# A change to a kernel

A Trainium2 kernel in Tile. Each change is traced through the code before it is run; then its result is given, and at the end why.

## The inputs

From the reference program:

~~~python
D_MODEL = 1024
BATCH = 1
SEQ = 1024
DEPTH = 1
PLE_DIM = 256
N_DIFF_HEADS = 8
DIFF_HEAD_DIM = 64
DIFF_V_DIM = 2 * DIFF_HEAD_DIM
N_RET_HEADS = 4
RET_KEY_DIM = 128
RET_VAL_DIM = 2 * RET_KEY_DIM
D_FF = 4 * D_MODEL
Q_BLOCK = 128
RET_CHUNK = 128
EPS = 1e-6
DIFF_QK_W = N_DIFF_HEADS * 2 * DIFF_HEAD_DIM
DIFF_V_W = N_DIFF_HEADS * DIFF_V_DIM
RET_QK_W = N_RET_HEADS * RET_KEY_DIM
RET_V_W = N_RET_HEADS * RET_VAL_DIM
IN_SPLITS = (DIFF_QK_W, DIFF_QK_W, DIFF_V_W,
             RET_QK_W, RET_QK_W, RET_V_W, RET_V_W,
             D_MODEL, D_MODEL)
D_IN = sum(IN_SPLITS)
kernel_name = "hybrid_diffattn_retention_gated_block"
_drawn_inputs = setup_inputs
def setup_inputs(seed: int = 0) -> dict:
    key = jax.random.key(seed)
    ks = jax.random.split(key, 24)
    f32 = jnp.float32
    nrm = lambda k, shape, s: (jax.random.normal(k, shape, f32) * s)
    gain = lambda k, shape: 1.0 + 0.02 * jax.random.normal(k, shape, f32)
    L = DEPTH
    return {
        "x": nrm(ks[0], (BATCH, SEQ, D_MODEL), 1.0),
        "p": nrm(ks[1], (DEPTH, BATCH, SEQ, PLE_DIM), 1.0),
        "g_mix": gain(ks[2], (L, D_MODEL)),
        "w_in": nrm(ks[3], (L, D_MODEL, D_IN), D_MODEL ** -0.5),
        "lam_q1": nrm(ks[4], (L, DIFF_HEAD_DIM), 0.1),
        "lam_k1": nrm(ks[5], (L, DIFF_HEAD_DIM), 0.1),
        "lam_q2": nrm(ks[6], (L, DIFF_HEAD_DIM), 0.1),
        "lam_k2": nrm(ks[7], (L, DIFF_HEAD_DIM), 0.1),
        "g_diff_sub": gain(ks[8], (L, DIFF_V_DIM)),
        "g_ret_sub": gain(ks[9], (L, N_RET_HEADS, RET_VAL_DIM)),
        "w_branch_diff": nrm(ks[10], (L, DIFF_V_W, D_MODEL), DIFF_V_W ** -0.5),
        "w_branch_ret": nrm(ks[11], (L, RET_V_W, D_MODEL), RET_V_W ** -0.5),
        "w_out": nrm(ks[12], (L, D_MODEL, D_MODEL), D_MODEL ** -0.5),
        "g_mlp": gain(ks[13], (L, D_MODEL)),
        "w_ff1": nrm(ks[14], (L, D_MODEL, D_FF), D_MODEL ** -0.5),
        "w_ff2": nrm(ks[15], (L, D_FF, D_MODEL), D_FF ** -0.5),
        "g_ple": gain(ks[16], (L, D_MODEL)),
        "w_ple_gate": nrm(ks[17], (L, D_MODEL, D_MODEL), D_MODEL ** -0.5),
        "w_ple": nrm(ks[18], (L, PLE_DIM, D_MODEL), PLE_DIM ** -0.5),
        "g_final": gain(ks[19], (D_MODEL,)),
    }
def setup_inputs(seed=0):
    import zlib
    import numpy as np
    out = dict(_drawn_inputs(seed))
    spreads = {}
    factors = {'g_mix': 2.93,
     'lam_k1': 4.391,
     'lam_q2': 4.605,
     'g_diff_sub': 178.721,
     'g_ret_sub': 75.953,
     'g_mlp': 10.022,
     'g_ple': 200.0,
     'g_final': 22.994,
     'p': 8.0,
     'w_ple_gate': 8.0,
     'w_ple': 8.0}
    for name, (base, spread) in spreads.items():
        noise = np.random.default_rng([zlib.crc32(name.encode()), seed]).standard_normal(out[name].shape)
        drawn = base * np.exp(spread * noise) if base else spread * noise
        out[name] = __import__('jax').numpy.asarray(drawn.astype(out[name].dtype))
    for name, factor in factors.items():
        out[name] = (out[name] * factor).astype(out[name].dtype)
    return out
~~~

## The kernel

This version passes the check below. Parts that the changes do not touch are left out, as marked.

~~~python
import math
from contextlib import ExitStack
import numpy as np
import concourse.bass as bass
import concourse.tile as tile
from concourse import mybir
from concourse._compat import with_exitstack
F32 = mybir.dt.float32
F32R = mybir.dt.float32r
AF = mybir.ActivationFunctionType
ALU = mybir.AluOpType
AX = mybir.AxisListType
PSUM = bass.MemoryType.PSUM
DRAM = bass.MemoryType.DRAM
P = 128
S = 1024
D = 1024
KT = D // P
ST = S // P
HALF = 512
HA = 8
HR = 4
DV = 256
DFF = 4096
DPLE = 256
EPS = 1e-6
LAM_INIT = 0.8 - 0.6 * math.exp(0.0)
C_QA, C_KA, C_VA, C_QR, C_KR, C_VR, C_GR, C_GA, C_GG = (
# ... lines 29 to 34 stand in the diff
    ret = np.zeros((P, HR, 3, P), np.float64)
    for h in range(HR):
        g = GAMMA[h]
        ret[:, h, 0, :] = (g ** (pos + 1.0))[None, :]
# ... lines 39 to 45 stand in the diff
        "alibi": np.ascontiguousarray(alibi.astype(np.float32)),
    }
@with_exitstack
def block_kernel(ctx: ExitStack, tc: tile.TileContext, t):
    nc = tc.nc
    count = [0]
    def uid(s):
        count[0] += 1
        return f"{s}_{count[0]}"
    big = ctx.enter_context(tc.tile_pool(name="big", bufs=1))
    small = ctx.enter_context(tc.tile_pool(name="small", bufs=1))
    pp = ctx.enter_context(tc.tile_pool(name="pp", bufs=2, space=PSUM))
    dram = ctx.enter_context(tc.tile_pool(name="dram", bufs=1, space=DRAM))
    def slot(tag, dt=F32, shape=(P, 2048), bufs=1):
        return big.tile(list(shape), dt, name=uid(tag), tag=tag, bufs=bufs)
    BANKS = {"mm": 2, "qk": 3, "sm": 2, "po": 1}
    def bank(tag="mm"):
        return pp.tile([P, HALF], F32, name=uid(tag), tag=tag, bufs=BANKS[tag])
    yr_d = dram.tile([P, KT, S], F32, name="yr_d")
    ya_d = dram.tile([P, KT, S], F32, name="ya_d")
    gt_d = dram.tile([P, 16, S], F32, name="gt_d")
    ident = small.tile([P, P], F32, name="ident")
    eps = small.tile([P, 1], F32, name="eps")
    mhalf = small.tile([P, 8], F32, name="mhalf")
    ones = small.tile([P, P], F32R, name="ones")
    gmlp = small.tile([P, KT], F32, name="gmlp")
    gple = small.tile([P, KT], F32, name="gple")
    gret = small.tile([P, KT], F32, name="gret")
    gdif = small.tile([P, 1], F32, name="gdif")
    lam2 = small.tile([P, 4], F32, name="lam2")
    neglam = small.tile([P, 1], F32, name="neglam")
    def stat(n=1):
        return small.tile([P, 8], F32, name=uid("stat"), tag="stat", bufs=16)[:, 0:n]
    def split(src, hi, lo, scale=None):
        if scale is None:
            nc.scalar.copy(out=hi, in_=src)
            nc.vector.tensor_tensor(out=lo, in0=src, in1=hi.bitcast(F32), op=ALU.subtract)
        else:
# ... lines 84 to 120 stand in the diff
        it = iter(tags)
        for half in range(2):
            row = []
            for quad in range(2):
                hi = slot(next(it), F32R).rearrange("p (k s) -> p k s", k=4)
                lo = slot(next(it), F32R).rearrange("p (k s) -> p k s", k=4)
                row.append((hi, lo))
            out.append(row)
        return out
    def act_at(act, half, kt):
        hi, lo = act[half][kt // 4]
        return hi[:, kt % 4, :], lo[:, kt % 4, :]
    def t_steps(act, half, wh, wl, evac):
        ps = bank()
        for kt in range(KT):
            ah, al = act_at(act, half, kt)
            nc.tensor.matmul(out=ps, lhsT=wh(kt), rhs=ah, start=(kt == 0), stop=False)
            nc.tensor.matmul(out=ps, lhsT=wh(kt), rhs=al, start=False, stop=False)
            nc.tensor.matmul(out=ps, lhsT=wl(kt), rhs=ah, start=False, stop=(kt == KT - 1))
            if kt == KT - 1:
                evac(ps)
            if kt % 2:
                yield
    def n_steps(act, st, wh, wl, ps):
        half, o = st // 4, (st % 4) * P
        for kt in range(KT):
            ah, al = act_at(act, half, kt)
            ah, al = ah[:, o:o + P], al[:, o:o + P]
            nc.tensor.matmul(out=ps, lhsT=ah, rhs=wh(kt), start=(kt == 0), stop=False)
            nc.tensor.matmul(out=ps, lhsT=ah, rhs=wl(kt), start=False, stop=False)
            nc.tensor.matmul(out=ps, lhsT=al, rhs=wh(kt), start=False, stop=(kt == KT - 1))
            if kt % 4 == 3:
                yield
    def run(steps):
        for _ in steps:
            pass
    queue = []
    def fill(n):
        while n > 0 and queue:
            try:
                next(queue[0])
                n -= 1
            except StopIteration:
                queue.pop(0)
    def drain():
        fill(1 << 30)
    def rstd_of(ss, n):
        w = ss.shape[1]
        ms = stat(w)
        nc.vector.tensor_scalar(out=ms, in0=ss, scalar1=1.0 / n, scalar2=EPS, op0=ALU.mult, op1=ALU.add)
        r = stat(w)
        nc.gpsimd.tensor_tensor(out=r, in0=ms, in1=mhalf[:, 0:w], op=ALU.pow)
        return r
    def norm_rows(x, xn):
        ss = stat()
        nc.scalar.activation(out=xn, in_=x, func=AF.Square, accum_out=ss)
        r = rstd_of(ss, D)
        nc.vector.tensor_scalar(out=xn, in0=x, scalar1=r, scalar2=None, op0=ALU.mult)
    def norm_turn(xn, gcol, act, half, kts):
        for kt in kts:
            ps = bank("sm")
# ... lines 182 to 184 left out
            hi, lo = act_at(act, half, kt)
            split(ps, hi, lo, scale=gcol[:, kt:kt + 1])
    def halves(tags):
        tiles = [slot(s).rearrange("p (a d) -> p a d", a=2) for s in tags]
        return lambda st: tiles[st // 2][:, st % 2, :]
    def hs(half):
        return slice(half * HALF, (half + 1) * HALF)
    x_d = t["x"][0]
    w_in = t["w_in"][0]
    T_TAGS = [f"T{i}" for i in range(8)]
    nc.sync.dma_start(out=ident, in_=t["ident"])
    nc.vector.memset(eps, EPS)
    nc.vector.memset(mhalf, -0.5)
    hT = act_tiles(T_TAGS)
    x0, xn0 = halves(("S0", "S1", "S2", "S3")), halves(("S7", "S8", "S9", "S10"))
    gbc = slot("Gb", F32, (P, D))
    def load_x0(st):
        nc.sync.dma_start(out=x0(st), in_=x_d[st * P:(st + 1) * P, :])
    def norm_st(st):
        xn = xn0(st)
        ss = stat()
        nc.scalar.activation(out=xn, in_=x0(st), func=AF.Square, accum_out=ss)
        r = rstd_of(ss, D)
        nc.vector.scalar_tensor_tensor(out=xn, in0=x0(st), scalar=r, in1=gbc, op0=ALU.mult, op1=ALU.mult)
        o = (st % 4) * P
        for quad in range(2):
            ps = bank("sm").rearrange("p (k s) -> p k s", s=P)
            for k in range(4):
                kt = quad * 4 + k
                nc.tensor.transpose(out=ps[:, k, :], in_=xn[:, kt * P:(kt + 1) * P], identity=ident)
            hi, lo = hT[st // 4][quad]
            split(ps, hi[:, :, o:o + P], lo[:, :, o:o + P])
    def load_constants():
        for dst, name in ((gmlp, "g_mlp"), (gple, "g_ple")):
            nc.sync.dma_start(out=dst, in_=t[name][0].rearrange("(k p) -> p k", p=P))
        nc.sync.dma_start(out=gret, in_=t["g_ret_sub"][0].rearrange("h (e p) -> p (h e)", p=P))
        nc.sync.dma_start(out=gdif, in_=t["g_diff_sub"][0].rearrange("(k p) -> p k", p=P))
        nc.vector.tensor_scalar(out=gdif, in0=gdif, scalar1=1.0 - LAM_INIT, scalar2=None, op0=ALU.mult)
        onesf = slot("S11")
        lamt = onesf[:, HALF:HALF + 256].rearrange("p (a d) -> p a d", a=4)
        nc.vector.memset(onesf[:, 0:P], 1.0 / P)
        nc.vector.tensor_copy(out=ones, in_=onesf[:, 0:P])
        for i, name in enumerate(("lam_q1", "lam_k1", "lam_q2", "lam_k2")):
            nc.sync.dma_start(out=lamt[:, i, :], in_=t[name].broadcast_to([P, 64]))
        for i in range(2):
            nc.vector.tensor_tensor(out=lamt[:, 2 * i, :], in0=lamt[:, 2 * i, :],
                                    in1=lamt[:, 2 * i + 1, :], op=ALU.mult)
            nc.vector.tensor_reduce(out=lam2[:, i:i + 1], in_=lamt[:, 2 * i, :], axis=AX.X, op=ALU.add)
        nc.scalar.activation(out=lam2[:, 2:4], in_=lam2[:, 0:2], func=AF.Exp)
        nc.vector.tensor_tensor(out=neglam, in0=lam2[:, 3:4], in1=lam2[:, 2:3], op=ALU.subtract)
        nc.vector.tensor_scalar(out=neglam, in0=neglam, scalar1=-LAM_INIT, scalar2=None, op0=ALU.add)
        rt = slot("S11").rearrange("p (h c n) -> p h c n", h=HR, n=P)[:, :, 0:3, :]
        nc.sync.dma_start(out=rt, in_=t["ret_tab"])
        return rt
    def cols_steps(act, w, c0, evac):
        wh, wl = load_cols(w, c0)
        for half in range(2):
            for u in range(2):
                yield from t_steps(act, half, lambda kt: wh[:, kt, u * P:(u + 1) * P],
                                   lambda kt: wl[:, kt, u * P:(u + 1) * P], lambda ps: evac(u, half, ps))
    def gate_steps(g):
        def evac(u, half, ps):
            o = slot("Ga", F32, (P, HALF), bufs=2)
            nc.scalar.copy(out=o, in_=ps)
            nc.sync.dma_start(out=gt_d[:, 2 * g + u, hs(half)], in_=o)
        return cols_steps(hT, w_in, C_GA + g * 256, evac)
    def qk_steps(cq, ck, evac):
# ... lines 252 to 261 stand in the diff
                if before:
                    before(st + a)
                steps = n_steps(hT, st + a, lambda kt: wh[:, kt, :], lambda kt: wl[:, kt, :], ps[:, a, :])
                next(steps)
                yield
                run(steps)
                if a == 1:
                    evac(st, ps)
                yield
    def bc4(a):
        return a[:, None, :].broadcast_to([P, 4, P])
    rtab = []
    def ret_qk(h):
        qd = slot("S0", F32R).rearrange("p (a s) -> p a s", a=2)
        kd = slot("S1", F32R).rearrange("p (a s) -> p a s", a=2)
        tmp = slot("S2").rearrange("p (a s) -> p a s", a=2)
        def evac(a, half, ps):
            f = tmp[:, a, hs(half)]
            nc.vector.tensor_tensor(
                out=f.rearrange("p (c n) -> p c n", n=P), in0=ps.rearrange("p (c n) -> p c n", n=P),
                in1=bc4(rtab[0][:, h, a, :]), op=ALU.mult)
            dst = kd if a else qd
            split(f, dst[:, 0, hs(half)], dst[:, 1, hs(half)])
        return (qd, kd, tmp), qk_steps(C_QR + h * P, C_KR + h * P, evac)
    def ret_kn(tmp):
        kn = slot("S3", F32R).rearrange("p (a c k) -> p a c k", a=2, k=P)
        for half in range(2):
            pt = bank("sm").rearrange("p (c k) -> p c k", k=P)
            for j in range(4):
                c = half * 4 + j
# ... lines 292 to 302 stand in the diff
            nc.scalar.activation(out=sg[:, st:st + 2, :], in_=ps, func=AF.Silu)
        return sg, v_steps(C_GR + h * DV, evac)
    PASSES = ((0, 0), (0, 1), (1, 0))
    def ret_scores(h, qd, kd):
        sT = slot("S7", F32R).rearrange("p (a c n) -> p a c n", a=2, n=P)
        s8 = slot("S8")
        st_f = s8[:, 0:S].rearrange("p (c n) -> p c n", n=P)
        for half in range(2):
            ps = bank("sm").rearrange("p (c n) -> p c n", n=P)
            four = slice(half * 4, half * 4 + 4)
            for j in range(4):
                cs = slice((half * 4 + j) * P, (half * 4 + j + 1) * P)
                for i, (x, y) in enumerate(PASSES):
                    nc.tensor.matmul(out=ps[:, j, :], lhsT=kd[:, x, cs], rhs=qd[:, y, cs],
                                     start=(i == 0), stop=(i == 2))
            nc.vector.tensor_tensor(out=st_f[:, four, :], in0=ps, in1=bc4(rtab[0][:, h, 2, :]), op=ALU.mult)
            split(st_f[:, four, :], sT[:, 0, four, :], sT[:, 1, four, :])
        return sT, s8[:, S:S + 2 * DV].rearrange("p (a e) -> p a e", a=2)
    def ret_chain(h, qd, kn, v, sg, sT, rfs):
        rsp = slot("Gb", F32R, (P, 1024)).rearrange("p (a b e) -> p a b e", a=2, b=2)
        ob = slot("S9").rearrange("p (c e) -> p c e", e=DV)
        gc = float(GAMMA[h] ** P)
        ss = stat(8)
        def update(c):
            up = bank("sm")[:, 0:DV]
            for i, (x, y) in enumerate(PASSES):
# ... lines 329 to 332 left out
            else:
                nc.vector.scalar_tensor_tensor(out=new, in0=rfs[:, (c - 1) % 2, :], scalar=gc, in1=up,
                                               op0=ALU.mult, op1=ALU.add)
            split(new, rsp[:, 0, c % 2, :], rsp[:, 1, c % 2, :])
        update(0)
        for c in range(ST):
            cs = slice(c * P, (c + 1) * P)
            if c % 2 == 0:
                ps = bank("qk").rearrange("p (a e) -> p a e", a=2)
# ... lines 342 to 344 left out
            for i, (l, r) in enumerate(mm):
                nc.tensor.matmul(out=ps[:, c % 2, :], lhsT=l, rhs=r, start=(i == 0), stop=(i == len(mm) - 1))
            if 0 < c + 1 < ST - 1:
                update(c + 1)
            nc.scalar.activation(out=ob[:, c, :], in_=ps[:, c % 2, :], func=AF.Square, accum_out=ss[:, c:c + 1])
            nc.vector.tensor_tensor(out=sg[:, c, :], in0=ps[:, c % 2, :], in1=sg[:, c, :], op=ALU.mult)
            fill(1)
        r = rstd_of(ss, DV)
        for c in range(ST):
            nc.vector.tensor_scalar(out=ob[:, c, :], in0=sg[:, c, :], scalar1=r[:, c:c + 1], scalar2=None, op0=ALU.mult)
        return ob
    def ret_turn(h, ob):
        yT = slot("S10").rearrange("p (e s) -> p e s", e=2)
        for e in range(2):
            for half in range(2):
                pt = bank("sm")
                for j in range(4):
                    nc.tensor.transpose(out=pt[:, j * P:(j + 1) * P],
                                        in_=ob[:, half * 4 + j, e * P:(e + 1) * P], identity=ident)
                nc.scalar.activation(out=yT[:, e, hs(half)], in_=pt, func=AF.Copy,
                                     scale=gret[:, h * 2 + e:h * 2 + e + 1])
# ... lines 366 to 374 stand in the diff
                src = ps[B64[c], :]
                if a == 0:
                    hi = qs[B64[c], c, sl]
                    nc.scalar.activation(out=hi, in_=src, func=AF.Copy, scale=0.125)
                    nc.vector.scalar_tensor_tensor(
                        out=qs[B64[1 - c], c, sl], in0=src, scalar=0.125, in1=hi.bitcast(F32),
                        op0=ALU.mult, op1=ALU.subtract)
                else:
                    for d in range(2):
                        nc.scalar.copy(out=kh[B64[d], c, sl], in_=src)
# ... lines 385 to 487 stand in the diff
                load_x0(i)
            norm_st(0)
        if st + 1 < ST:
            norm_st(st + 1)
        if st == ST - 2:
# ... lines 493 to 499 stand in the diff
    kn = ret_kn(qkd[2])
    for h in range(HR):
        if h:
            v, steps = ret_v(h)
            run(steps)
        sg, steps = ret_gr(h)
        for _ in range(4):
            next(steps)
        sT, rfs = ret_scores(h, qkd[0], qkd[1])
        run(steps)
        if h + 1 < HR:
# ... lines 511 to 518 stand in the diff
        drain()
# ... lines 520 to 545 stand in the diff
            nt = 2 * g + u
            sg = slot("Ga", F32, (P, HALF), bufs=2)
            nc.sync.dma_start(out=sg, in_=gt_d[:, gbase + nt, hs(half)])
            nc.scalar.activation(out=sg, in_=sg, func=AF.Sigmoid)
            finish(nt, half, ps, sg, mixr[g][:, u, hs(half)])
        return cols_steps(act, w, g * 256, evac)
# ... lines 552 to 558 stand in the diff
        yr.extend(act_tiles(T_TAGS))
# ... lines 560 to 572 stand in the diff
    def fin_a(nt, half, ps, sg, m):
        nc.vector.tensor_tensor(out=sg, in0=ps, in1=sg, op=ALU.mult)
        nc.vector.tensor_tensor(out=sg, in0=sg, in1=m, op=ALU.add)
# ... lines 576 to 586 stand in the diff
            ps = bank()
            run(n_steps(mixed, st, lambda kt: wq[kt // 4][0][:, kt % 4, :], lambda kt: wq[kt // 4][1][:, kt % 4, :], ps))
            xa = xs(st)[:, n0:n0 + HALF]
            nc.vector.tensor_tensor(out=xa, in0=ps, in1=xa, op=ALU.add)
            if n0:
                norm_rows(xs(st), xn(st))
                if st == 4:
                    h2T = act_tiles(T_TAGS)
                if st in (5, 6):
                    norm_turn(xn, gmlp, h2T, 0, range((st - 5) * 4, (st - 4) * 4))
    for c in range(DFF // 256):
        w1h, w1l = load_cols(t["w_ff1"][0], c * 256)
        w2h, w2l = load_pair(t["w_ff2"][0], c * 256)
        uh, ul = [slot(s, F32R).rearrange("p (k s) -> p k s", k=2) for s in SIDE[2 * (c % 2):2 * (c % 2) + 2]]
        for half in range(2):
            for f in range(2):
                def evac(ps):
                    r = slot("Ga", F32, (P, HALF), bufs=2)
                    nc.scalar.activation(out=r, in_=ps, func=AF.Relu)
                    nc.vector.scalar_tensor_tensor(out=r, in0=ps, scalar=0.0, in1=r, op0=ALU.max, op1=ALU.mult)
                    split(r, uh[:, f, hs(half)], ul[:, f, hs(half)])
                run(t_steps(h2T, half, lambda kt: w1h[:, kt, f * P:(f + 1) * P],
                            lambda kt: w1l[:, kt, f * P:(f + 1) * P], evac))
# ... lines 610 to 624 stand in the diff
            nc.sync.dma_start(out=gfin, in_=t["g_final"].unsqueeze(0).broadcast_to([P, D]))
        last = c == DFF // 256 - 1
        for st in range(ST):
            ss_ = slice(st * P, (st + 1) * P)
            for n0 in (0, HALF):
                ps = bank("qk")
                mm = [(a[:, k, ss_], w[:, k, n0:n0 + HALF]) for k in range(2)
                      for a, w in ((uh, w2h), (uh, w2l), (ul, w2h))]
                for i, (l, r) in enumerate(mm):
                    nc.tensor.matmul(out=ps, lhsT=l, rhs=r, start=(i == 0), stop=(i == len(mm) - 1))
                xa = xs(st)[:, n0:n0 + HALF]
                nc.vector.tensor_tensor(out=xa, in0=ps, in1=xa, op=ALU.add)
            if last:
                if st == 0:
                    xn = halves(SIDE)
                    h3T = act_tiles(T_TAGS)
                norm_rows(xs(st), xn(st))
                if st in (5, 6):
                    norm_turn(xn, gple, h3T, 0, range((st - 5) * 4, (st - 4) * 4))
    ss_a = stat(8)
    for n0 in (0, HALF):
        wq = [load_quad(t["w_ple_gate"][0], quad, n0, SIDE[2 * quad:2 * quad + 2] if n0 else None) for quad in range(2)]
        for st in range(ST):
            ss_ = slice(st * P, (st + 1) * P)
            pe = bank("qk")
            mm = [(a[:, k, ss_], w[:, k, n0:n0 + HALF]) for k in range(2)
                  for a, w in ((pT[0], wph), (pT[0], wpl), (pT[1], wph))]
            for i, (l, r) in enumerate(mm):
                nc.tensor.matmul(out=pe, lhsT=l, rhs=r, start=(i == 0), stop=(i == len(mm) - 1))
            ps = bank()
            run(n_steps(h3T, st, lambda kt: wq[kt // 4][0][:, kt % 4, :], lambda kt: wq[kt // 4][1][:, kt % 4, :], ps))
            if n0 == 0 and st < 2:
                norm_turn(xn, gple, h3T, 1, range(st * 4, st * 4 + 4))
            sg = slot("Ga", F32, (P, HALF), bufs=2)
            nc.scalar.activation(out=sg, in_=ps, func=AF.Sigmoid)
            nc.vector.tensor_tensor(out=sg, in0=pe, in1=sg, op=ALU.mult)
            xa = xs(st)[:, n0:n0 + HALF]
            nc.vector.tensor_tensor(out=xa, in0=sg, in1=xa, op=ALU.add)
# ... lines 663 to 671 stand in the diff
            r = rstd_of(ss, D)
            for m0 in (0, HALF):
                nc.vector.scalar_tensor_tensor(out=ob[:, m0:m0 + HALF], in0=xs(st)[:, m0:m0 + HALF], scalar=r,
                                               in1=gfin[:, m0:m0 + HALF], op0=ALU.mult, op1=ALU.mult)
                nc.sync.dma_start(out=t["out"][0, ss_, m0:m0 + HALF], in_=ob[:, m0:m0 + HALF])
_INS = ["x", "p", "g_mix", "w_in", "lam_q1", "lam_k1", "lam_q2", "lam_k2", "g_diff_sub", "g_ret_sub",
        "w_branch_diff", "w_branch_ret", "w_out", "g_mlp", "w_ff1", "w_ff2", "g_ple", "w_ple_gate",
        "w_ple", "g_final"]
def kernel(**inputs):
    import concourse.bacc as bacc
    from concourse.bass_utils import run_bass_kernel_spmd
    nc = bacc.Bacc("TRN2", target_bir_lowering=False, num_devices=1, dynamic_dma_scratch_size=2048)
    arrays, t = {}, {}
    given = {name: np.ascontiguousarray(inputs[name]) for name in _INS}
    given.update(shape_constants())
    for name, a in given.items():
        arrays[f"in_{name}"] = a
        t[name] = nc.dram_tensor(f"in_{name}", a.shape, mybir.dt.from_np(a.dtype), kind="ExternalInput").ap()
    t["out"] = nc.dram_tensor("out_0", (1, S, D), F32, kind="ExternalOutput").ap()
# ... lines 691 to 694 left out
~~~

## The check

Each version is built for the chip and then run in the instruction-level simulator with its race detector on. The run must end, and the outputs must be finite and agree with the reference within bounds. A version can fail by a data race, a semaphore race, a deadlock, NaN or inf, wrong values, a read of memory that it has not written, or a refusal by the build. The simulator fills memory that was never written with NaN and refuses most reads of bytes that still belong to an earlier tile. Tile gives a tile its slot at its first write; tiles of one tag take their slots in the order in which the code first writes them, while other ready work may be reordered; a deadlock over slots is found when the kernel is built.

## Change 1, to the kernel above

~~~diff
--- before.py
+++ after.py
@@ -29,6 +29,9 @@
     0, 1024, 2048, 3072, 3584, 4096, 5120, 6144, 7168)
 GAMMA = [1.0 - 2.0 ** (-5.0 - h) for h in range(HR)]
 MASKED = -1e30
+GATES = (1, 2, 1, 2, 1, 1, 0)
+PLAN = [(2, 3, 4, 5, 7, 8, 9, 10)] * 5 + [(2, 2, 3, 4, 4, 5, 5, 7)] * 2 + [(3, 3, 4, 4, 4, 5, 5, 7)]
+LAST = 6
 def shape_constants():
     ident = np.eye(P, dtype=np.float32)
     pos = np.arange(P, dtype=np.float64)
@@ -39,7 +42,7 @@
         ret[:, h, 1, :] = (P ** -0.5 * g ** (P - 1.0 - pos))[None, :]
         ret[:, h, 2, :] = (pos[:, None] <= pos[None, :]) * g ** (-float(P))
     dist = 896.0 + pos[:, None] - np.arange(S, dtype=np.float64)[None, :]
-    alibi = np.stack([np.where(dist >= 0, -(2.0 ** -(h + 1.0)) * dist, MASKED) for h in range(HA)])
+    alibi = np.where(dist >= 0, -0.5 * dist, MASKED)
     return {
         "ident": ident,
         "ret_tab": np.ascontiguousarray(ret.astype(np.float32)),
@@ -84,37 +87,34 @@
             nc.scalar.activation(out=hi, in_=src, func=AF.Copy, scale=scale)
             nc.vector.scalar_tensor_tensor(
                 out=lo, in0=src, scalar=scale, in1=hi.bitcast(F32), op0=ALU.mult, op1=ALU.subtract)
-    def load_w(parts, tags=None, pieces=1):
-        raw = slot("raw", bufs=2)
-        for dst, src in parts:
-            nc.sync.dma_start(out=dst(raw), in_=src)
+    def load_w(sources, tags=None):
         hi = slot(tags[0], F32R) if tags else slot("wh", F32R, bufs=2)
         lo = slot(tags[1], F32R) if tags else slot("wl", F32R, bufs=2)
-        n = 2048 // pieces
-        for i in range(pieces):
-            c = slice(i * n, (i + 1) * n)
-            split(raw[:, c], hi[:, c], lo[:, c])
+        for i, src in enumerate(sources):
+            raw = raw_tile()
+            nc.sync.dma_start(out=raw.rearrange("p (a n) -> p a n", n=src.shape[-1]), in_=src)
+            c = slice(i * 1024, (i + 1) * 1024)
+            split(raw, hi[:, c], lo[:, c])
         return hi, lo
-    def w_cols(w, c0, n, k0=0, k1=KT):
+    def raw_tile():
+        return slot("raw", F32, (P, 1024), bufs=3)
+    def w_block(w, c0, n, k0, k1):
         return w[k0 * P:k1 * P, c0:c0 + n].rearrange("(kt p) n -> p kt n", p=P)
-    def load_cols(w, c0, pieces=1):
+    def load_cols(w, c0):
         f = lambda a: a.rearrange("p (kt n) -> p kt n", n=256)
-        n = KT // pieces
-        parts = [(lambda r, i=i: f(r)[:, i * n:(i + 1) * n, :], w_cols(w, c0, 256, i * n, (i + 1) * n))
-                 for i in range(pieces)]
-        hi, lo = load_w(parts, pieces=pieces)
+        hi, lo = load_w([w_block(w, c0, 256, 0, 4), w_block(w, c0, 256, 4, 8)])
         return f(hi), f(lo)
     def load_qk(cq, ck):
         f = lambda a: a.rearrange("p (a kt n) -> p a kt n", a=2, n=P)
-        hi, lo = load_w([(lambda r: f(r)[:, 0], w_cols(w_in, cq, P)), (lambda r: f(r)[:, 1], w_cols(w_in, ck, P))])
+        hi, lo = load_w([w_block(w_in, ck, P, 0, KT), w_block(w_in, cq, P, 0, KT)])
         return f(hi), f(lo)
     def load_quad(w, quad, n0, tags=None):
-        f = lambda r: r.rearrange("p (k n) -> p k n", k=4)
-        hi, lo = load_w([(f, w_cols(w, n0, HALF, quad * 4, quad * 4 + 4))], tags)
+        f = lambda a: a.rearrange("p (k n) -> p k n", k=4)
+        hi, lo = load_w([w_block(w, n0, HALF, quad * 4 + k, quad * 4 + k + 2) for k in (0, 2)], tags)
         return f(hi), f(lo)
     def load_pair(w, r0, tags=None):
-        f = lambda r: r.rearrange("p (k n) -> p k n", k=2)
-        hi, lo = load_w([(f, w[r0:r0 + 256, :].rearrange("(k p) n -> p k n", p=P))], tags)
+        f = lambda a: a.rearrange("p (k n) -> p k n", k=2)
+        hi, lo = load_w([w_block(w, 0, D, r0 // P + k, r0 // P + k + 1) for k in (0, 1)], tags)
         return f(hi), f(lo)
     def act_tiles(tags):
         out = []
@@ -252,10 +252,10 @@
         wh, wl = load_qk(cq, ck)
         for a in (1, 0):
             for half in range(2):
-                yield from t_steps(hT, half, lambda kt: wh[:, a, kt, :], lambda kt: wl[:, a, kt, :],
+                yield from t_steps(hT, half, lambda kt: wh[:, 1 - a, kt, :], lambda kt: wl[:, 1 - a, kt, :],
                                    lambda ps: evac(a, half, ps))
-    def v_steps(c0, evac, before=None, pieces=1):
-        wh, wl = load_cols(w_in, c0, pieces)
+    def v_steps(c0, evac, before=None):
+        wh, wl = load_cols(w_in, c0)
         for st in range(0, ST, 2):
             ps = bank().rearrange("p (a n) -> p a n", a=2)
             for a in range(2):
@@ -292,11 +292,11 @@
                 nc.tensor.transpose(out=pt[:, j, :], in_=tmp[:, 1, c * P:(c + 1) * P], identity=ident)
             split(pt, kn[:, 0, half * 4:half * 4 + 4, :], kn[:, 1, half * 4:half * 4 + 4, :])
         return kn
-    def ret_v(h, before=None, pieces=1):
+    def ret_v(h, before=None):
         vh = slot("S4", F32R).rearrange("p (c e) -> p c e", e=DV)
         vl = slot("S5", F32R).rearrange("p (c e) -> p c e", e=DV)
         return (vh, vl), v_steps(C_VR + h * DV, lambda st, ps: split(ps, vh[:, st:st + 2, :], vl[:, st:st + 2, :]),
-                                 before, pieces)
+                                 before)
     def ret_gr(h):
         sg = slot("S6").rearrange("p (c e) -> p c e", e=DV)
         def evac(st, ps):
@@ -366,9 +366,9 @@
         nc.sync.dma_start(out=yr_d[:, h * 2:h * 2 + 2, :], in_=yT)
     B64 = (slice(0, 64), slice(64, 128))
     def att_qk(h):
-        qs = slot("S0", F32R).rearrange("p (c s) -> p c s", c=2)
-        kh = slot("S1", F32R).rearrange("p (c s) -> p c s", c=2)
-        kl = slot("S2", F32R).rearrange("p (c s) -> p c s", c=2)
+        qs, kh, kl = [slot(s, F32R).rearrange("p (c s) -> p c s", c=2)
+                      for s in (("S0", "S1", "S2"), ("S9", "S10", "S11"))[h % 2]]
+        qkh[h] = qs, kh, kl
         def evac(a, half, ps):
             sl = hs(half)
             for c in range(2):
@@ -385,103 +385,103 @@
                     for d in range(2):
                         nc.vector.tensor_tensor(out=kl[B64[d], c, sl], in0=src,
                                                 in1=kh[B64[c], c, sl].bitcast(F32), op=ALU.subtract)
-        return (qs, kh, kl), qk_steps(C_QA + h * P, C_KA + h * P, evac)
+        yield from qk_steps(C_QA + h * P, C_KA + h * P, evac)
     def att_v(pair):
-        vh = slot("S3", F32R).rearrange("p (c e) -> p c e", e=256)
-        vl = slot("S4", F32R).rearrange("p (c e) -> p c e", e=256)
-        return (vh, vl), v_steps(C_VA + pair * 256,
-                                 lambda st, ps: split(ps, vh[:, st:st + 2, :], vl[:, st:st + 2, :]))
-    def att_core(h, qs, kh, kl, vh, vl, plan, at_tags):
-        bias = slot("Gb", F32, (P, S))
-        nc.sync.dma_start(out=bias, in_=t["alibi"][h])
+        vh, vl = [slot(s, F32R).rearrange("p (c e) -> p c e", e=256) for s in ("S3", "S4")]
+        vhl[pair] = vh, vl
+        yield from v_steps(C_VA + pair * 256,
+                           lambda st, ps: split(ps, vh[:, st:st + 2, :], vl[:, st:st + 2, :]))
+    qkh, vhl, probs, turned, po = {}, {}, {}, {}, {}
+    bias = []
+    def scores(b):
+        h, i = b // ST, b % ST
+        qs, kh, kl = qkh[h]
+        if b == 0:
+            bias.append(slot("Gb", F32, (P, S)))
+            nc.sync.dma_start(out=bias[0], in_=t["alibi"])
+        elif i == 0:
+            nc.scalar.mul(out=bias[0], in_=bias[0], mul=0.5)
+        w = (i + 1) * P
+        qsl = slice(i * P, (i + 1) * P)
+        mx, z = stat(4), stat(2)
+        pr = slot(("S5", "S6")[i % 2]).rearrange("p (c k) -> p c k", c=2)
+        for c in range(2):
+            for k0 in range(0, w, HALF):
+                kw = min(HALF, w - k0)
+                n = k0 // HALF
+                ps = bank("qk")[:, 0:kw]
+                for m, kk in enumerate((kh, kl)):
+                    nc.tensor.matmul(out=ps, lhsT=qs[:, c, qsl], rhs=kk[:, c, k0:k0 + kw],
+                                     start=(m == 0), stop=(m == 1))
+                nc.vector.tensor_tensor_reduce(
+                    out=pr[:, c, k0:k0 + kw], in0=ps, in1=bias[0][:, S - w + k0:S - w + k0 + kw], scale=-1.0,
+                    scalar=mx[:, 2 * c:2 * c + 1] if n else 3e38, op0=ALU.add, op1=ALU.min,
+                    accum_out=mx[:, 2 * c + n:2 * c + n + 1])
+            pc = pr[:, c, 0:w]
+            nc.scalar.activation(out=pc, in_=pc, func=AF.Exp, scale=-1.0,
+                                 bias=mx[:, 2 * c + n:2 * c + n + 1], accum_out=z[:, c:c + 1])
+        rz = stat(2)
+        nc.vector.reciprocal(out=rz, in_=z)
+        p0, p1 = pr[:, 0, 0:w], pr[:, 1, 0:w]
+        nc.gpsimd.tensor_scalar(out=p1, in0=p1, scalar1=rz[:, 1:2], scalar2=neglam, op0=ALU.mult, op1=ALU.mult)
+        nc.vector.scalar_tensor_tensor(out=p0, in0=p0, scalar=rz[:, 0:1], in1=p1, op0=ALU.mult, op1=ALU.add)
+        probs[b] = p0
+    def turn(b):
+        i, g = b % ST, b // 2
+        if b % 2 == 0:
+            turned[g] = [slot(s, F32R).rearrange("p (k q) -> p k q", q=256) for s in ("S7", "S8")]
+        ath, atl = turned[g]
+        q = slice(b % 2 * P, b % 2 * P + P)
+        for k0 in range(0, i + 1, 4):
+            n = min(4, i + 1 - k0)
+            tp = bank("sm").rearrange("p (k q) -> p k q", q=P)[:, 0:n, :]
+            for k in range(n):
+                nc.tensor.transpose(out=tp[:, k, :], in_=probs[b][:, (k0 + k) * P:(k0 + k + 1) * P], identity=ident)
+            split(tp, ath[:, k0:k0 + n, q], atl[:, k0:k0 + n, q])
+    def weigh(g):
+        h = g // 4
+        if g % 2 == 0:
+            po[g // 2] = bank("po")
+        vh, vl = vhl[h // 2]
+        ath, atl = turned[g]
         eo = (h % 2) * P
-        probs, turned, po = {}, {}, {}
-        def scores(i):
-            w = (i + 1) * P
-            qsl = slice(i * P, (i + 1) * P)
-            mx, z = stat(4), stat(2)
-            pr = slot(("S5", "S6")[i % 2]).rearrange("p (c k) -> p c k", c=2)
-            for c in range(2):
-                for k0 in range(0, w, HALF):
-                    kw = min(HALF, w - k0)
-                    n = k0 // HALF
-                    ps = bank("qk")[:, 0:kw]
-                    for m, kk in enumerate((kh, kl)):
-                        nc.tensor.matmul(out=ps, lhsT=qs[:, c, qsl], rhs=kk[:, c, k0:k0 + kw],
-                                         start=(m == 0), stop=(m == 1))
-                    nc.vector.tensor_tensor_reduce(
-                        out=pr[:, c, k0:k0 + kw], in0=ps, in1=bias[:, S - w + k0:S - w + k0 + kw], scale=-1.0,
-                        scalar=mx[:, 2 * c:2 * c + 1] if n else 3e38, op0=ALU.add, op1=ALU.min,
-                        accum_out=mx[:, 2 * c + n:2 * c + n + 1])
-                pc = pr[:, c, 0:w]
-                nc.scalar.activation(out=pc, in_=pc, func=AF.Exp, scale=-1.0,
-                                     bias=mx[:, 2 * c + n:2 * c + n + 1], accum_out=z[:, c:c + 1])
-            rz = stat(2)
-            nc.vector.reciprocal(out=rz, in_=z)
-            p0, p1 = pr[:, 0, 0:w], pr[:, 1, 0:w]
-            nc.gpsimd.tensor_scalar(out=p1, in0=p1, scalar1=rz[:, 1:2], scalar2=neglam, op0=ALU.mult, op1=ALU.mult)
-            nc.vector.scalar_tensor_tensor(out=p0, in0=p0, scalar=rz[:, 0:1], in1=p1, op0=ALU.mult, op1=ALU.add)
-            probs[i] = p0
-        def turn(i):
-            g, b = i // 2, i % 2
-            if b == 0:
-                tags = at_tags[g % len(at_tags)]
-                turned[g] = [slot(s, F32R).rearrange("p (k q) -> p k q", q=256) for s in tags]
-            ath, atl = turned[g]
-            for k0 in range(0, i + 1, 4):
-                n = min(4, i + 1 - k0)
-                tp = bank("sm").rearrange("p (k q) -> p k q", q=P)[:, 0:n, :]
-                for k in range(n):
-                    nc.tensor.transpose(out=tp[:, k, :], in_=probs[i][:, (k0 + k) * P:(k0 + k + 1) * P],
-                                        identity=ident)
-                split(tp, ath[:, k0:k0 + n, b * P:(b + 1) * P], atl[:, k0:k0 + n, b * P:(b + 1) * P])
-        def weigh(g):
-            if g % 2 == 0:
-                po[g // 2] = bank("po")
-            ath, atl = turned[g]
-            nkt = 2 * g + 2
-            for k in range(nkt):
-                q0 = P if k == nkt - 1 else 0
-                out = po[g // 2][:, (g % 2) * 256 + q0:(g % 2) * 256 + 256]
-                for n, (v, a) in enumerate(((vh, ath), (vh, atl), (vl, ath))):
-                    nc.tensor.matmul(out=out, lhsT=v[:, k, eo:eo + P], rhs=a[:, k, q0:256],
-                                     start=(k == 0 and n == 0), stop=(k == nkt - 1 and n == 2))
-        def squares(j):
-            o = slot("o", F32, (P, HALF))
-            sq = slot("sq", F32, (P, HALF))
-            nc.vector.tensor_copy(out=o, in_=po[j])
-            nc.scalar.activation(out=sq, in_=po[j], func=AF.Square)
-            s11 = slot("S11", F32R).rearrange("p (a q) -> p a q", a=4)
-            split(sq, s11[:, 0, :], s11[:, 1, :])
-            return o, sq, s11
-        def finish(j, o, rt, s11):
-            pm = bank("sm")
-            nc.tensor.matmul(out=pm, lhsT=ones, rhs=s11[:, 0, :], start=True, stop=False)
-            nc.tensor.matmul(out=pm, lhsT=ones, rhs=s11[:, 1, :], start=False, stop=True)
-            nc.scalar.activation(out=rt, in_=pm, func=AF.Sqrt, bias=eps)
-            for k in range(4):
-                nc.vector.reciprocal(out=rt[:, k * P:(k + 1) * P], in_=rt[:, k * P:(k + 1) * P])
-            nc.vector.scalar_tensor_tensor(out=o, in0=o, scalar=gdif, in1=rt, op0=ALU.mult, op1=ALU.mult)
-            nc.sync.dma_start(out=ya_d[:, h, hs(j)], in_=o)
-        scores(0)
+        nkt = 2 * (g % 4) + 2
+        for k in range(nkt):
+            q0 = P if k == nkt - 1 else 0
+            out = po[g // 2][:, (g % 2) * 256 + q0:(g % 2) * 256 + 256]
+            for n, (v, a) in enumerate(((vh, ath), (vh, atl), (vl, ath))):
+                nc.tensor.matmul(out=out, lhsT=v[:, k, eo:eo + P], rhs=a[:, k, q0:256],
+                                 start=(k == 0 and n == 0), stop=(k == nkt - 1 and n == 2))
+    def squares(j):
+        o = slot("o", F32, (P, HALF))
+        sq = slot("sq", F32, (P, HALF))
+        nc.vector.tensor_copy(out=o, in_=po[j])
+        nc.scalar.activation(out=sq, in_=po[j], func=AF.Square)
+        s2 = slot("s2", F32R, (P, 1024)).rearrange("p (a q) -> p a q", a=2)
+        split(sq, s2[:, 0, :], s2[:, 1, :])
+        return j, o, sq, s2
+    def finish(j, o, rt, s2):
+        pm = bank("sm")
+        nc.tensor.matmul(out=pm, lhsT=ones, rhs=s2[:, 0, :], start=True, stop=False)
+        nc.tensor.matmul(out=pm, lhsT=ones, rhs=s2[:, 1, :], start=False, stop=True)
+        nc.scalar.activation(out=rt, in_=pm, func=AF.Sqrt, bias=eps)
+        for k in range(4):
+            nc.vector.reciprocal(out=rt[:, k * P:(k + 1) * P], in_=rt[:, k * P:(k + 1) * P])
+        nc.vector.scalar_tensor_tensor(out=o, in0=o, scalar=gdif, in1=rt, op0=ALU.mult, op1=ALU.mult)
+        nc.sync.dma_start(out=ya_d[:, j // 2, hs(j % 2)], in_=o)
+    def att_tile(b, n):
+        if b + 1 < HA * ST:
+            scores(b + 1)
         late = None
-        for i in range(ST):
-            if i + 1 < ST:
-                scores(i + 1)
-            if i in (2, 4, 6):
-                weigh(i // 2 - 1)
-                if i == 4:
-                    late = squares(0)
-            fill(plan[i])
-            turn(i)
-            if late:
-                finish(0, *late)
-                late = None
-        fill(plan[8])
-        weigh(3)
-        late = squares(1)
-        fill(plan[9])
-        finish(1, *late)
+        if b % 2 == 0 and b:
+            weigh(b // 2 - 1)
+            if b % 4 == 0:
+                late = squares(b // 4 - 1)
+        fill(n)
+        if b < HA * ST:
+            turn(b)
+        if late:
+            finish(*late)
     def start_st(st):
         if st == 0:
             for i in range(1, ST):
@@ -493,7 +493,7 @@
             rtab.append(load_constants())
     load_x0(0)
     nc.sync.dma_start(out=gbc, in_=t["g_mix"].broadcast_to([P, D]))
-    v, steps = ret_v(0, start_st, pieces=2)
+    v, steps = ret_v(0, start_st)
     run(steps)
     qkd, steps = ret_qk(0)
     run(steps)
@@ -511,8 +511,7 @@
             nxt, steps = ret_qk(h + 1)
             queue.append(steps)
         else:
-            qk, steps = att_qk(0)
-            queue.append(steps)
+            queue.append(att_qk(0))
         ob = ret_chain(h, qkd[0], kn, v, sg, sT, rfs)
         fill(4)
         ret_turn(h, ob)
@@ -520,26 +519,11 @@
         if h + 1 < HR:
             qkd = nxt
             kn = ret_kn(qkd[2])
-    PLAN = (1, 1, 1, 1, 2, 2, 3, 5, 2, 3)
-    v, steps = att_v(0)
-    run(steps)
-    for h in range(HA - 1):
-        queue.append(gate_steps(h))
-        nxt, steps = att_qk(h + 1)
-        queue.append(steps)
-        if h % 2:
-            nv, steps = att_v(h // 2 + 1)
-            queue.append(steps)
-        att_core(h, *qk, *v, PLAN, (("S7", "S8"), ("S9", "S10")))
-        drain()
-        qk = nxt
-        if h % 2:
-            v = nv
     def reload(src, act, half):
-        for quad in range(2):
-            raw = slot("raw", bufs=2).rearrange("p (k s) -> p k s", k=4)
-            nc.sync.dma_start(out=raw, in_=src[:, quad * 4:quad * 4 + 4, hs(half)])
-            split(raw, *act[half][quad])
+        for k in range(0, KT, 2):
+            raw = raw_tile().rearrange("p (k s) -> p k s", k=2)
+            nc.sync.dma_start(out=raw, in_=src[:, k:k + 2, hs(half)])
+            split(raw, *[a[:, k % 4:k % 4 + 2, :] for a in act[half][k // 4]])
     mixr = {}
     def branch_steps(act, w, gbase, g, finish):
         def evac(u, half, ps):
@@ -552,7 +536,7 @@
     def fin_r(nt, half, ps, sg, m):
         nc.vector.tensor_tensor(out=m, in0=ps, in1=sg, op=ALU.mult)
     def ret_branch(g):
-        mixr[g] = slot(("S9", "S10", "S0", "S1")[g]).rearrange("p (u s) -> p u s", u=2)
+        mixr[g] = slot(("S0", "S1", "S2", "S9")[g]).rearrange("p (u s) -> p u s", u=2)
         yield from branch_steps(yr, t["w_branch_ret"][0], 8, g, fin_r)
     yr = []
     def reload_yr():
@@ -560,13 +544,26 @@
         for half in range(2):
             reload(yr_d, yr, half)
         yield
-    queue.append(gate_steps(HA - 1))
-    queue.append(reload_yr())
-    for g in range(4):
-        queue.append(ret_branch(g))
-    att_core(HA - 1, *qk, *v, (2, 2, 3, 3, 3, 4, 3, 4, 2, 3), (("S7", "S8"),))
+    gates = iter(range(8))
+    scores(0)
+    for h in range(HA):
+        if h % 2 == 0:
+            queue.append(att_v(h // 2))
+        if h + 1 < HA:
+            queue.append(att_qk(h + 1))
+            for _ in range(GATES[h]):
+                queue.append(gate_steps(next(gates)))
+        else:
+            queue.append(reload_yr())
+            for g in range(4):
+                queue.append(ret_branch(g))
+        for i in range(ST):
+            att_tile(h * ST + i, PLAN[h][i])
+        if h + 1 < HA:
+            drain()
+    att_tile(HA * ST, LAST)
     drain()
-    ya = act_tiles(["S2", "S3", "S4", "S5", "S6", "S7", "S8", "S11"])
+    ya = act_tiles(["S3", "S4", "S5", "S6", "S7", "S8", "S10", "S11"])
     for half in range(2):
         reload(ya_d, ya, half)
     mixed = act_tiles(T_TAGS)
@@ -576,11 +573,11 @@
         split(sg, *act_at(mixed, half, nt))
     for g in range(4):
         run(branch_steps(ya, t["w_branch_diff"][0], 0, g, fin_a))
-    SIDE = ("S2", "S5", "S8", "S11")
+    SIDE = ("S5", "S8", "S10", "S11")
     xs = halves(("S3", "S4", "S6", "S7"))
     for st in range(ST):
         nc.sync.dma_start(out=xs(st), in_=x_d[st * P:(st + 1) * P, :])
-    xn = halves(("S9", "S10", "S0", "S1"))
+    xn = halves(("S9", "S0", "S1", "S2"))
     for n0 in (0, HALF):
         wq = [load_quad(t["w_out"][0], quad, n0, SIDE[2 * quad:2 * quad + 2] if n0 else None) for quad in range(2)]
         for st in range(ST):
@@ -610,15 +607,16 @@
                 if c == 0 and half == 0:
                     norm_turn(xn, gmlp, h2T, 1, range(f * 4, f * 4 + 4))
         if c == 1:
-            pn = slot("raw", bufs=2).rearrange("p (c e) -> p c e", e=DPLE)
-            nc.sync.dma_start(out=pn, in_=t["p"][0, 0].rearrange("(c p) e -> p c e", p=P))
-            pT = [slot(s, F32R).rearrange("p (k s) -> p k s", k=2) for s in ("S9", "S10")]
-            for k in range(2):
-                for half in range(2):
+            pT = [slot(s, F32R).rearrange("p (k s) -> p k s", k=2) for s in ("S9", "S2")]
+            p_d = t["p"][0, 0].rearrange("(c p) e -> p c e", p=P)
+            for half in range(2):
+                pn = raw_tile().rearrange("p (c e) -> p c e", e=DPLE)
+                nc.sync.dma_start(out=pn, in_=p_d[:, half * 4:half * 4 + 4, :])
+                for k in range(2):
                     pt = bank("sm")
                     for j in range(4):
                         nc.tensor.transpose(out=pt[:, j * P:(j + 1) * P],
-                                            in_=pn[:, half * 4 + j, k * P:(k + 1) * P], identity=ident)
+                                            in_=pn[:, j, k * P:(k + 1) * P], identity=ident)
                     split(pt, pT[0][:, k, hs(half)], pT[1][:, k, hs(half)])
             wph, wpl = load_pair(t["w_ple"][0], 0, ("S0", "S1"))
             gfin = slot("Gb", F32, (P, D))
@@ -663,9 +661,7 @@
             if n0 == 0:
                 nc.scalar.activation(out=sg, in_=xa, func=AF.Square, accum_out=ss_a[:, st:st + 1])
                 continue
-            if st % 2 == 0:
-                obt = slot("raw", bufs=2).rearrange("p (a d) -> p a d", a=2)
-            ob = obt[:, st % 2, :]
+            ob = raw_tile()
             ss = stat()
             nc.scalar.activation(out=sg, in_=xa, func=AF.Square, accum_out=ss)
             nc.vector.tensor_tensor(out=ss, in0=ss, in1=ss_a[:, st:st + 1], op=ALU.add)
~~~

### Trace

1. The hunks in order.
- Constants: adds `GATES`, a per-head `PLAN` and `LAST`; the alibi table becomes one [P, S] array.
- `load_w`: tag `raw` goes from 2 × [P, 2048] to 3 × [P, 1024]; each piece is loaded and split separately. `load_qk` now stores K first.
- `qk_steps` indexes `1 - a`; `v_steps` and `ret_v` lose `pieces`.
- `att_qk` becomes a generator using S0-S2 for even heads and S9-S11 for odd ones, publishing into `qkh`. `att_v` publishes into `vhl`.
- `att_core` becomes `scores`, `turn`, `weigh`, `squares`, `finish` and `att_tile` over a global block number `b` of 0..64. S7/S8 hold the turned probabilities; a new tag `s2` holds the split squares.
- `reload`, `ret_branch`, `ya`, `SIDE`, `xn`, `pT`, `pn` and `ob` move to other tags or smaller raw tiles.
- The main loop queues V, QK and gate work per head and drains after every head but the last.

2. Space. `raw` was 2 × 8192 = 16384 bytes per partition and becomes 3 × 4096 = 12288. `s2` adds 4096. The net is 0, and no other tag changes its size.

3. Weight layout. With `n=256`, pieces `kt` 0-3 and 4-7 fill columns 0:1024 and 1024:2048, as `p (kt n)` expects. A quad piece is 2 × 512 and a pair piece is 1 × 1024. For `qk_steps`, `a=1` reads `wh[:, 0]`, which holds `ck`, and `a=0` reads `wh[:, 1]`, which holds `cq`. These agree.

4. Alibi. Head 0 uses `-0.5 * dist`; each later head runs `nc.scalar.mul(out=bias[0], in_=bias[0], mul=0.5)`, giving 2^-(h+1). The mask ends at about -7.8e27, still finite and decisive. The multiply for head h+1 is emitted after `scores` of the last block of head h, so that block's reads precede the overwrite and Tile orders them.

5. PSUM `po`, one buffer. At b=2 `weigh(0)` opens po[0]; at b=4 `weigh(1)` finishes it and `squares(0)` reads it; at b=6 `weigh(2)` opens po[1]. At b=64 `weigh(31)` and `squares(15)` close the last one. `ya_d[:, j // 2, hs(j % 2)]` maps j=15 to head 7, half 1. In code order every reader precedes the next first write.

6. Turned tiles on S7/S8. At even b, `weigh(b // 2 - 1)` comes before `turn(b)`, which makes the new pair. For the last k, `q0 = P` avoids the half that the even block never wrote. No unwritten columns are read here.

7. Step counts of the generators, needed because `scores(b + 1)` runs ahead of `fill(n)`.
- `v_steps`: per `a`, one yield after `next(steps)` and one after `run(steps)`; 2 × 2 × 4 pairs = 16. Rows for a pair are evacuated at steps 4, 8, 12 and 16.
- `qk_steps`: `t_steps` yields at kt 1, 3, 5, 7, so 4 per call and 16 in all. K half 0 is evacuated at step 4, K half 1 at 8, Q half 0 at 12, Q half 1 at 16.
- A gate takes 16. `StopIteration` costs no count in `fill`.

8. Are V rows ready for `weigh`? In heads 0, 2 and 4 the first two fills give 2+3 = 5 steps, and 4 are needed for c=0,1. In head 6 they give 2+2 = 4, exactly enough for `weigh(24)` at b=50. `weigh(25)` at b=52 needs 8 steps and has 2+2+3+4 = 11; `weigh(26)` needs 12 and has 20. `weigh(27)` comes after the drain. V is ready everywhere.

9. Is QK of the next head ready for `scores`? At i=7 of head h, `att_tile` calls `scores(b + 1)`, whose head is h+1, before that tile's own fill and before `drain()`. So only the fills of i=0..6 count.
- Head 0: 2+3+4+5+7+8+9 = 38 against 16 (V) + 16 (QK) = 32. Ready; heads 2 and 4 are the same.
- Heads 1 and 3: 38 against 16. Ready.
- Head 5: `PLAN[5]` gives 2+2+3+4+4+5+5 = 25 against 16, since odd heads queue no V. Ready.
- Head 6: `PLAN[6]` again gives 25, but `h % 2 == 0` queues `att_v(3)` first, 16 steps. That leaves 25 - 16 = 9 steps for `att_qk(7)`.

10. Following head 6. After 9 steps of `att_qk(7)`, `kh` and `kl` hold both halves, and the first Q `t_steps` has done kt 0 and 1 only. Its `evac(0, 0, ps)`, the only writer of `qs[B64[c], c, 0:512]`, comes at step 12, or fill count 28. At b=55 the first act is `scores(56)`: `qkh[7]` exists, since the generator started, so no Python key error arises. Then `nc.tensor.matmul(out=ps, lhsT=qs[:, c, qsl], ...)` reads `qs[:, 0, 0:128]`. No instruction has written this tile at that point in the code.

11. Could something save this read? The queue is empty when head 6 starts, because head 5 ends with `drain()`, and `GATES[6]` is 0, so no order of gates matters. The 7 steps of `PLAN[6][7]` and the drain come after the read in the code, so no read-after-write dependency exists for Tile to enforce; the later write can only become a write after that read. The tile is on S9, last used by `qs` of head 5, so those bytes are either another tile's or not assigned at all. The read is wrong on every schedule.

12. The rest, briefly. In head 7, `ret_branch` 0-2 take S0-S2, whose last reader was `scores(55)`. `ret_branch(3)` takes S9 only after 1 + 48 = 49 queue steps, and the fills including `LAST` total 35 + 6 = 41, so it starts in the final drain, after `scores(63)`. `ya` leaves S0, S1, S2 and S9 to `mixr`; `xn` takes those four once `mixr` is read. `pT` on S9 and S2 and `w_ple` on S0 and S1 follow the last `norm_turn` of `gmlp` at c=0. The three `raw` slots each have their readers right behind the load. These places close.

13. Weighing. One fault stands and it is certain: `scores(56)` uses the queries of head 7 three queue steps before their first evacuation. The likely report is a read of a tile never written, or of bytes of an earlier tile. A refusal or a slot deadlock in the build is a less likely form, since the tile has no slot before its first write. The forecast is failure by an unwritten read.

Verdict before the run: it reads memory that it has not written, or goes out of bounds (chance of passing: 4 in 100).

### Result

The version read memory that it had not written, or went out of bounds.

~~~text
RuntimeError: Attempt to read data for sbuf tensor S9_1087_8410 (id: 618) accessed memory that's potentially conflicting with
  - S9_846_6938 (line 63, id: 484)
~~~

## Trying a fix

Steps 9 to 11 found it: `S9_1087_8410` is head 7's `qs`, `S9_846_6938` likely head 5's; line 63 lies in `slot`. `PLAN[6]` must give at least 28 steps before `scores(56)`. Only head 6 falls short, so its own row is mended.

~~~diff
--- before.py
+++ after.py
@@ -31,5 +31,5 @@
 MASKED = -1e30
 GATES = (1, 2, 1, 2, 1, 1, 0)
-PLAN = [(2, 3, 4, 5, 7, 8, 9, 10)] * 5 + [(2, 2, 3, 4, 4, 5, 5, 7)] * 2 + [(3, 3, 4, 4, 4, 5, 5, 7)]
+PLAN = [(2, 3, 4, 5, 7, 8, 9, 10)] * 5 + [(2, 2, 3, 4, 4, 5, 5, 7), (2, 3, 4, 5, 5, 6, 7, 0), (3, 3, 4, 4, 4, 5, 5, 7)]
 LAST = 6
 def shape_constants():
~~~

The first seven fills of head 6 now give 2+3+4+5+5+6+7 = 32, so `att_v(3)` and `att_qk(7)` both finish before `scores(56)`. V has 5, 14 and 25 steps where 4, 8 and 12 are needed. No tile or size changes, and S3, S4 and S9 to S11 lose their old readers before these fills. The risk left is a fault in head 7 or the later phases that this read hid; their tag orders appear to close. Chance of passing: 90 in 100.

The patched version passed the check.

The pass confirms that the added steps remove the unwritten read and that no later fault trips the check with this row; the patched version was not run on a chip. The patch cures the fault. It issues all 32 steps where 28 suffice, and `PLAN[6][7]` of 0 leaves block 55 no queue work between `scores(56)` and `turn(55)`. A `drain()` before the last `att_tile` of a head would also supply the order.

## Why change 1 failed

The rule is that Tile orders a read only after writes that stand before it in the code. A queued generator writes its tile only when `fill` or `drain()` advances it, so the steps issued before `scores(b + 1)` have to reach the first Q evacuation. Before the change, `drain()` followed each of those `att_core(...)` calls and the next head's scores came only in the next one. A chip would be harmed (not run): the queries are written after the matmul in the code, so it would use stale bytes.

The trace in hindsight. Steps 9 and 10 decided it: 9 steps reach `att_qk(7)` where 12 are needed, 3 short. Step 11 rightly closed off a rescue, since a later write cannot order an earlier read. The recounts hold: fills 38 for heads 0 to 4, 35+6 = 41 for head 7, 49 steps before `ret_branch(3)`, and `raw` plus `s2` at net 0 bytes. The result settles step 11's open choice of bytes: the message shows a conflict with an earlier S9 tile. Beyond the build having accepted their slots, the failing run says nothing about the places of step 12 in head 7 and after it; the patched version, which leaves them unchanged, ran through them and passed.

To carry over. When a change moves the first read of the next unit's tiles ahead of a `drain()`, sum the queue steps issued before that read, head by head, against the step that writes the tile; check most carefully the unit that has an extra queue entry but a smaller plan.
